# A change to a kernel

A Trainium2 kernel in Tile. Each change is traced through the code before it is run; then its result is given, and at the end why.

## The inputs

From the reference program:

~~~python
D_MODEL = 1024
BATCH = 1
SEQ = 256
DEPTH = 1
A_HEADS = 8
A_HEAD_DIM = 64
A_WIDTH = A_HEADS * A_HEAD_DIM
MOBA_BLOCK = 256
MOBA_TOPK = 3
MOBA_Q_CHUNK = 32
B_HEADS = 8
B_NOPE = 64
B_ROPE = 32
B_V = 64
B_WIDTH = B_HEADS * B_V
Q_LORA = 256
KV_LORA = 128
MLA_Q_BLOCK = 128
PEER_HEADS = 8
PEER_NKEYS = 128
PEER_EXPERTS = PEER_NKEYS * PEER_NKEYS
PEER_HALF = 128
PEER_QDIM = 2 * PEER_HALF
PEER_TOPK = 16
PEER_TOKEN_CHUNK = 128
ROPE_THETA = 10000.0
RMS_EPS = 1e-6
IN_WIDTHS = (A_WIDTH, A_WIDTH, A_WIDTH, Q_LORA, KV_LORA, B_ROPE, D_MODEL, D_MODEL)
IN_TOTAL = 3 * A_WIDTH + Q_LORA + KV_LORA + B_ROPE + 2 * D_MODEL
kernel_name = "hybrid_moba_mla_peer_block"
_drawn_inputs = setup_inputs
def setup_inputs(seed: int = 0) -> dict:
    key = jax.random.key(seed)
    ks = jax.random.split(key, 20)
    f32 = jnp.float32
    L = DEPTH
    def nrm(k, shape, scale):
        return jax.random.normal(k, shape, f32) * scale
    def gain(k, shape):
        return 1.0 + 0.02 * jax.random.normal(k, shape, f32)
    x = jax.random.normal(ks[0], (BATCH, SEQ, D_MODEL), f32)
    positions = jnp.broadcast_to(jnp.arange(SEQ, dtype=jnp.int32), (BATCH, SEQ))
    return {
        "x": x,
        "positions": positions,
        "mix_norm_g": gain(ks[1], (L, D_MODEL)),
        "w_in": nrm(ks[2], (L, D_MODEL, IN_TOTAL), D_MODEL ** -0.5),
        "q_norm_g": gain(ks[3], (L, Q_LORA)),
        "w_q_up": nrm(ks[4], (L, Q_LORA, B_HEADS * (B_NOPE + B_ROPE)), Q_LORA ** -0.5),
        "kv_norm_g": gain(ks[5], (L, KV_LORA)),
        "w_kv_up": nrm(ks[6], (L, KV_LORA, B_HEADS * (B_NOPE + B_V)), KV_LORA ** -0.5),
        "w_branch_a": nrm(ks[7], (L, A_WIDTH, D_MODEL), A_WIDTH ** -0.5),
        "w_branch_b": nrm(ks[8], (L, B_WIDTH, D_MODEL), B_WIDTH ** -0.5),
        "w_out": nrm(ks[9], (L, D_MODEL, D_MODEL), D_MODEL ** -0.5),
        "ffn_norm_g": gain(ks[10], (L, D_MODEL)),
        "w_peer_query": nrm(ks[11], (L, D_MODEL, PEER_HEADS * PEER_QDIM), D_MODEL ** -0.5),
        "peer_sub_keys_1": nrm(ks[12], (L, PEER_HEADS, PEER_NKEYS, PEER_HALF), PEER_HALF ** -0.5),
        "peer_sub_keys_2": nrm(ks[13], (L, PEER_HEADS, PEER_NKEYS, PEER_HALF), PEER_HALF ** -0.5),
        "peer_expert_u": nrm(ks[14], (L, PEER_EXPERTS, D_MODEL), D_MODEL ** -0.5),
        "peer_expert_v": nrm(ks[15], (L, PEER_EXPERTS, D_MODEL), (PEER_HEADS * PEER_TOPK) ** -0.5),
        "final_norm_g": gain(ks[16], (D_MODEL,)),
    }
def setup_inputs(seed=0):
    import zlib
    import numpy as np
    out = dict(_drawn_inputs(seed))
    spreads = {}
    factors = {'mix_norm_g': 8.0,
     'q_norm_g': 8.0,
     'kv_norm_g': 8.0,
     'ffn_norm_g': 45.906,
     'final_norm_g': 8.203}
    for name, (base, spread) in spreads.items():
        noise = np.random.default_rng([zlib.crc32(name.encode()), seed]).standard_normal(out[name].shape)
        drawn = base * np.exp(spread * noise) if base else spread * noise
        out[name] = __import__('jax').numpy.asarray(drawn.astype(out[name].dtype))
    for name, factor in factors.items():
        out[name] = (out[name] * factor).astype(out[name].dtype)
    return out
~~~

## The kernel

This version passes the check below. Parts that the changes do not touch are left out, as marked.

~~~python
import math
from contextlib import ExitStack
import ml_dtypes
import numpy as np
import concourse.bass as bass
import concourse.tile as tile
from concourse import mybir
from concourse._compat import with_exitstack
F32 = mybir.dt.float32
F32R = mybir.dt.float32r
BF = mybir.dt.bfloat16
U32 = mybir.dt.uint32
I32 = mybir.dt.int32
AF = mybir.ActivationFunctionType
OP = mybir.AluOpType
AX = mybir.AxisListType
P = 128
T = 256
NT = 2
D = 1024
ND = 8
H = 8
EPS = 1e-6
NEG = -1.0e30
NA = 7
NCAND = 16 + 8 * NA + 8
CHUNKS = (416, 512, 512, 512, 512, 512, 512, 512)
SCALE_A = 1.0 / math.sqrt(64)
SCALE_B = 1.0 / math.sqrt(96)
NLA = 14
NLA1 = 7
C_ID, C_FREQ, C_W = 0, 128, 176
B_ID, B_MASK, B_I16, B_IOTA, B_W = 0, 128, 384, 640, 1664
@with_exitstack
def block_kernel(ctx, tc, consts, constb, pos, x, g_mix, g_ffn, g_fin, w_in, g_q, w_qup, g_kv, w_kvup,
                 w_ba, w_bb, w_out, w_pq, keys, exp_u, exp_v, out):
    nc = tc.nc
    V, S, G, PE = nc.vector, nc.scalar, nc.gpsimd, nc.tensor
    ctx.enter_context(tc.manual_schedule())
    per = ctx.enter_context(tc.tile_pool(name="per", bufs=1))
    wp = ctx.enter_context(tc.tile_pool(name="wp", bufs=4))
    ps = ctx.enter_context(tc.tile_pool(name="ps", bufs=1, space=bass.MemoryType.PSUM))
    dram = ctx.enter_context(tc.tile_pool(name="dram", bufs=1, space=bass.MemoryType.DRAM))
    def acc():
        return ps.tile([P, 512], F32, name="acc", tag="acc", bufs=4)
    def sct():
        return ps.tile([P, 512], F32, name="sc", tag="sc", bufs=2)
    def trt():
        return ps.tile([P, 512], F32, name="tr", tag="tr", bufs=2)
    units = []
    def add(ap, w):
        units.append((ap, w))
        return len(units) - 1
    def flat_units(t, off, n, w):
        return [add(t[:, off + u * w: off + (u + 1) * w], w) for u in range(n)]
    def chunk_units(c):
        return flat_units(w_in, sum(CHUNKS[:c]) * 8, 4, 2 * CHUNKS[c])
    U_C = {c: chunk_units(c) for c in range(3)}
    U_QUP = flat_units(w_qup, 0, 2, 768)
    U_KVUP = flat_units(w_kvup, 0, 1, 1024)
    for c in range(3, 8):
        U_C[c] = chunk_units(c)
    U_BA = [flat_units(w_ba, 2048 * hf, 2, 1024) for hf in range(2)]
    U_BB = [flat_units(w_bb, 2048 * hf, 2, 1024) for hf in range(2)]
    U_OUT = {}
# ... lines 66 to 70 left out
    U_Q, U_U, U_V = {}, {}, {}
    def add_q(h):
        for c in range(2 * h, 2 * h + 2):
            units.append((w_pq[c * P:(c + 1) * P, :], 1024))
            U_Q[c] = len(units) - 1
    def add_u(j):
        units.append((exp_u[j], 1024))
        U_U[j] = len(units) - 1
    for h in range(H):
        add_q(h)
    for j in range(NLA):
        add_u(j)
    for j in range(P):
        if j + NLA < P:
            add_u(j + NLA)
        units.append((exp_v[:, j, :], 1024))
        U_V[j] = len(units) - 1
    lo_eng = {i: True for c in range(4, 8) for i in U_C[c]}
    lo_eng.update({i: True for hf in range(2) for i in U_BA[hf]})
    lo_eng.update({U_Q[i]: True for i in range(16)})
    lo_eng.update({U_U[j]: True for j in range(NLA + 1)})
    raw, split = {}, {}
    state = {"dma": 0, "split": 0, "end": len(units), "cap": U_V[0]}
    def emit_dma():
        i = state["dma"]
        if i >= state["end"]:
            return
        ap, w = units[i]
        raw[i] = wp.tile([P, 1024], F32, name="raw")
        nc.sync.dma_start(raw[i][:, :w], ap)
        state["dma"] += 1
    def emit_split():
        i = state["split"]
        if i >= state["end"]:
            return
        while state["dma"] <= min(i + 3, state["cap"] - 1):
            emit_dma()
        ap, w = units[i]
        r = raw.pop(i)
        hi = wp.tile([P, 1024], F32R, name="hi")
        lo = wp.tile([P, 1024], F32R, name="lo")
        S.activation(hi[:, :w], r[:, :w], AF.Copy)
        e = G if lo_eng.get(i) else V
        e.tensor_tensor(lo[:, :w], r[:, :w], hi[:, :w].bitcast(F32), op=OP.subtract)
        split[i] = (hi, lo)
        state["split"] += 1
    def wget(i, ahead=2):
        while state["split"] <= min(i + ahead, state["cap"] - 1):
            emit_split()
        return split.pop(i)
    def mm3(o, sh, sl, mh, ml, start, stop):
        PE.matmul(o, sh, mh, start=start, stop=False)
        PE.matmul(o, sh, ml, start=False, stop=False)
        PE.matmul(o, sl, mh, start=False, stop=stop)
    cst = per.tile([P, C_W], F32, name="cst")
    ident = cst[:, C_ID:C_ID + P]
    cb = per.tile([P, B_W], BF, name="cb")
    identb = cb[:, B_ID:B_ID + P]
    maskb = cb[:, B_MASK:B_MASK + 2 * P]
    i16b = cb[:, B_I16:B_I16 + 256].rearrange("p (a k) -> p a k", a=16)
    iota8 = cb[:, B_IOTA:B_IOTA + 1024].rearrange("p (n t) -> p n t", t=8)
    small = per.tile([P, 64], F32, name="small")
    nc.gpsimd.memset(small[:, 63:64], -0.5)
    h2h = per.tile([P, ND, T], F32R, name="h2h")
    h2l = per.tile([P, ND, T], F32R, name="h2l")
    ijT = per.tile([P, 2, T], BF, name="ijT")
    gT = per.tile([P, T], F32, name="gT")
    x2d = dram.tile([T, D], F32, name="x2d")
    p1 = ExitStack()
    pb = p1.enter_context(tc.tile_pool(name="pb", bufs=1))
    def n4(name):
        return pb.tile([P, 1024], F32, name=name, tag="n4", bufs=8)
    def t8(name):
        return pb.tile([P, 8, T], F32R, name=name, tag="t8", bufs=4)
    xt = [n4("x0"), n4("x1")]
    gb = n4("gb")
    for hf in range(2):
        cs = slice(hf * 512, (hf + 1) * 512)
        nc.sync.dma_start(xt[0][:, cs], x[0:P, cs])
        nc.sync.dma_start(gb[:, cs], g_mix[:, cs].to_broadcast([P, 512]))
    nc.scalar.dma_start(cst, consts)
    emit_dma()
    nc.sync.dma_start(xt[1], x[P:2 * P, :])
    for _ in range(3):
        emit_dma()
    posi = pb.tile([P, NT], I32, name="posi")
    nc.gpsimd.dma_start(posi, pos)
    gqb = pb.tile([P, 384], F32, name="gqb")
    nc.gpsimd.dma_start(gqb[:, :256], g_q.to_broadcast([P, 256]))
    nc.gpsimd.dma_start(gqb[:, 256:], g_kv.to_broadcast([P, 128]))
    nc.gpsimd.dma_start(cb, constb)
    def rsqrt_mean(ss, n):
        G.tensor_scalar(ss, ss, 1.0 / n, EPS, op0=OP.mult, op1=OP.add)
        G.tensor_tensor(ss, ss, small[:, 63:64], op=OP.pow)
    def quad_T(src, dh, dl, t, b0, nb=4, scale=None, ps_=trt):
        tr = ps_()
        for b in range(nb):
            PE.transpose(tr[:, b * P:(b + 1) * P], src[:, b * P:(b + 1) * P], ident)
        tv = tr[:, :nb * P].rearrange("p (b n) -> p b n", b=nb)
        dst = (slice(None), slice(b0, b0 + nb), slice(t * P, (t + 1) * P))
        if scale is None:
            S.activation(dh[dst], tv, AF.Copy)
            V.tensor_tensor(dl[dst], tv, dh[dst].bitcast(F32), op=OP.subtract)
        else:
            S.activation(dh[dst], tv, AF.Copy, scale=scale)
            V.scalar_tensor_tensor(dl[dst], tv, scale, dh[dst].bitcast(F32), op0=OP.mult, op1=OP.subtract)
    hTh, hTl = t8("hTh"), t8("hTl")
    xg = [n4("xg") for _ in range(NT)]
    def gain_mul(t):
        for hf in range(2):
            cs = slice(hf * 512, (hf + 1) * 512)
            V.tensor_tensor(xg[t][:, cs], xt[t][:, cs], gb[:, cs], op=OP.mult)
    def gain_T(t):
        if t == 1:
            gain_mul(1)
        for hf in range(2):
            quad_T(xg[t][:, hf * 512:(hf + 1) * 512], hTh, hTl, t, 4 * hf)
        if t == 1:
            emit_split()
    gain_mul(0)
    rs1 = [small[:, t:t + 1] for t in range(NT)]
    def row_scales():
        for t in range(NT):
            junk = n4("junk")
            S.activation(junk, xt[t], AF.Square, accum_out=rs1[t])
            rsqrt_mean(rs1[t], D)
    def step(ids, u, nd, w, th, tl, tiles, before=None):
        hi, lo = wget(ids[u], 0 if before else 2)
        n = 2 if nd > 1 else 1
        for t in range(NT):
            if before:
                before(t)
            sl = slice(t * P, (t + 1) * P)
            for k in range(n):
                db = n * u + k
                mm3(tiles[t][:, :w], th[:, db, sl], tl[:, db, sl],
                    hi[:, k * w:(k + 1) * w], lo[:, k * w:(k + 1) * w], db == 0, db == nd - 1)
    def chunk(c, between=()):
        tiles = [acc(), acc()]
        for u in range(4):
            step(U_C[c], u, ND, CHUNKS[c], hTh, hTl, tiles, before=gain_T if c == u == 0 else None)
            if u < len(between):
                between[u]()
        return tiles
    def rope(dst, src, cs, sn, nh, half):
        tc_ = pb.tile([P, 512], F32, name="rc", tag="rc", bufs=2)
        ts_ = pb.tile([P, 512], F32, name="rs", tag="rs", bufs=2)
        w = nh * 2 * half
        sh = [P, nh, 2, half]
        s4 = src.rearrange("p h (z f) -> p h z f", z=2)
        V.tensor_tensor(tc_[:, :w].rearrange("p (h z f) -> p h z f", h=nh, z=2), s4,
                        cs[:, None, None, :].to_broadcast(sh), op=OP.mult)
        V.tensor_tensor(ts_[:, :w].rearrange("p (h z f) -> p h z f", h=nh, z=2), s4,
                        sn[:, None, None, :].to_broadcast(sh), op=OP.mult)
        c3 = tc_[:, :w].rearrange("p (h z) -> p h z", h=nh)
        s3 = ts_[:, :w].rearrange("p (h z) -> p h z", h=nh)
        G.tensor_tensor(dst[:, :, :half], c3[:, :, :half], s3[:, :, half:], op=OP.subtract)
        G.tensor_tensor(dst[:, :, half:], c3[:, :, half:], s3[:, :, :half], op=OP.add)
    posf = pb.tile([P, NT], F32, name="posf")
    V.tensor_copy(posf, posi)
    ang = pb.tile([P, NT, 48], F32, name="ang")
    kk = pb.tile([P, NT, 48], F32, name="kk")
    arg = pb.tile([P, 2, NT, 48], F32, name="arg")
    trig = pb.tile([P, 2, NT, 48], F32, name="trig")
    trs = pb.tile([P, 2, NT, 32], F32, name="trs")
    def angles():
        for t in range(NT):
            V.tensor_scalar(ang[:, t], cst[:, C_FREQ:C_FREQ + 48], posf[:, t:t + 1], None, op0=OP.mult)
        MAGIC = 1.5 * 2.0 ** 23
        C1 = 6.28125
        C2 = float(np.float32(np.round((2 * math.pi - C1) * 2 ** 20) / 2 ** 20))
        C3 = 2 * math.pi - C1 - C2
        for w in range(2):
# ... lines 244 to 253 left out
    def sines():
        S.activation(trig, arg, AF.Sin)
        for t in range(NT):
            V.tensor_scalar(trs[:, :, t], trig[:, :, t, :32], rs1[t], None, op0=OP.mult)
    lat = chunk(0, (lambda: None, row_scales, angles))
    sines()
    cTh = pb.tile([P, 3, T], F32R, name="cTh")
    cTl = pb.tile([P, 3, T], F32R, name="cTl")
    kpe = pb.tile([P, NT, 32], F32, name="kpe")
    cn = [n4("cn"), n4("cn")]
    def latent_sums(t):
        c = cn[t]
        S.activation(c[:, :416], lat[t][:, :416], AF.Copy, scale=rs1[t])
        for k, (a, b) in enumerate(((0, 256), (256, 384))):
            ss = small[:, 4 + 2 * t + k:5 + 2 * t + k]
            S.activation(c[:, 512 + a:512 + b], c[:, a:b], AF.Square, accum_out=ss)
            rsqrt_mean(ss, b - a)
    def latent_norm(t):
        c = cn[t]
        for k, (a, b) in enumerate(((0, 256), (256, 384))):
            ss = small[:, 4 + 2 * t + k:5 + 2 * t + k]
            V.scalar_tensor_tensor(c[:, 512 + a:512 + b], c[:, a:b], ss, gqb[:, a:b], op0=OP.mult, op1=OP.mult)
        rope(kpe[:, t:t + 1, :], c[:, None, 384:416], trig[:, 0, t, 32:48], trig[:, 1, t, 32:48], 1, 16)
# ... lines 277 to 279 left out
    qaT = pb.tile([P, 4, T], F32, name="qaT", tag="t4", bufs=4)
    kaT = pb.tile([P, 4, T], F32, name="kaT", tag="t4", bufs=4)
    def qa_evac(tiles, which):
        for t in range(NT):
            rope(qk_n[t][:, which * 512:(which + 1) * 512].rearrange("p (h z) -> p h z", h=H),
                 tiles[t].rearrange("p (h z) -> p h z", h=H), trs[:, 0, t], trs[:, 1, t], H, 32)
    def qa_T(which, dst):
        for t in range(NT):
            tr = trt()
            for b in range(4):
                PE.transpose(tr[:, b * P:(b + 1) * P],
                             qk_n[t][:, which * 512 + b * P:which * 512 + (b + 1) * P], ident)
            S.activation(dst[:, :, t * P:(t + 1) * P], tr.rearrange("p (b n) -> p b n", b=4), AF.Copy)
# ... lines 293 to 301 left out
    vb = [pb.tile([P, 512], F32, name="vb", tag="v", bufs=4) for _ in range(NT)]
    va = [pb.tile([P, 512], F32, name="va", tag="v", bufs=4) for _ in range(NT)]
    for hf in range(2):
        tiles = [acc(), acc()]
        hi, lo = wget(U_QUP[hf])
# ... lines 307 to 316 left out
    hi, lo = wget(U_KVUP[0])
# ... lines 318 to 332 left out
        S.activation(va[t], vps[t], AF.Copy, scale=rs1[t])
    qbT = t8("qbT")
    kbT = t8("kbT")
    def mla_T(src, dst, t, hf):
        tr = acc()
        for b in range(4):
            h = 4 * hf + b
            PE.transpose(tr[:96, b * P:(b + 1) * P], src[t][:, h * 96:(h + 1) * 96], ident)
        V.tensor_copy(dst.bitcast(F32)[:96, 4 * hf:4 * hf + 4, t * P:(t + 1) * P],
                      tr[:96].rearrange("p (b n) -> p b n", b=4))
    mla_steps = [(s, d, t, hf) for s, d in ((qb_n, qbT), (kb_n, kbT)) for t in range(NT) for hf in range(2)]
    ya = pb.tile([P, NT, 512], F32, name="ya", tag="y", bufs=2)
    yb = pb.tile([P, NT, 512], F32, name="yb", tag="y", bufs=2)
# ... lines 346 to 351 left out
    live = {}
    def att_a(i):
# ... lines 354 to 358 left out
        st = pb.tile([P, 8], F32, name="st", tag="st", bufs=4)
# ... lines 360 to 362 left out
        p = pb.tile([P, 384], F32, name="p", tag="p", bufs=2)
        S.activation(p[:, :128], s[:, 256:384], AF.Exp, bias=st[:, 2:3], scale=sc, accum_out=st[:, 4:5])
        S.activation(p[:, 128:], s[:, :256], AF.Exp, bias=st[:, 3:4], scale=sc, accum_out=st[:, 5:6])
        live[i] = (p, st)
    def att_b(i):
        p, st = live[i]
        tr = trt()
        for b in range(3):
            PE.transpose(tr[:, b * P:(b + 1) * P], p[:, b * P:(b + 1) * P], ident)
        pt = pb.tile([P, 384], F32, name="pt", tag="pt", bufs=2)
        V.tensor_copy(pt, tr[:, :384])
        live[i] = (pt, st, tr)
    def att_c(i):
        q, k, v, h, sc, y = heads[i]
        pt, st, tr = live.pop(i)
        hs = slice(h * 64, (h + 1) * 64)
        PE.matmul(tr[:, 384:448], pt[:, :128], v[0][:, hs], start=True, stop=True)
        PE.matmul(tr[:, 448:512], pt[:, 128:256], v[0][:, hs], start=True, stop=False)
        PE.matmul(tr[:, 448:512], pt[:, 256:384], v[1][:, hs], start=False, stop=True)
        V.reciprocal(st[:, 6:8], st[:, 4:6])
        V.tensor_tensor(y[:, :, hs], tr[:, 384:512].rearrange("p (t z) -> p t z", t=2),
                        st[:, 6:8, None].to_broadcast([P, 2, 64]), op=OP.mult)
    tg = [[pb.tile([P, 1024], F32, name=f"tg{g}{t}") for t in range(NT)] for g in range(2)]
# ... lines 386 to 388 left out
    def y_T(y, g, t):
        if t == 0:
            yT[g] = [pb.tile([P, 4, T], F32R, name=f"yT{g}{k}", tag="t4", bufs=4) for k in range(2)]
        quad_T(y[:, t], yT[g][0], yT[g][1], t, 0, ps_=acc)
    def gate_gen(c):
        tiles = [acc(), acc()]
        for u in range(4):
            step(U_C[4 + c], u, ND, 512, hTh, hTl, tiles)
            if u == 3:
                for t in range(NT):
                    S.activation(tg[c // 2][t][:, (c % 2) * 512:(c % 2 + 1) * 512], tiles[t], AF.Tanh,
                                 scale=rsh[:, t:t + 1])
            yield
    def branch_gen(g, hf):
        tiles = [acc(), acc()]
        cs = slice(hf * 512, (hf + 1) * 512)
        for u in range(2):
            step((U_BA, U_BB)[g][hf], u, 4, 512, yT[g][0], yT[g][1], tiles)
            if u == 1:
                for t in range(NT):
                    V.scalar_tensor_tensor(tg[g][t][:, cs], tg[g][t][:, cs], 1.0, tiles[t], op0=OP.add, op1=OP.mult)
                    if g == 1:
                        V.tensor_tensor(tg[1][t][:, cs], tg[1][t][:, cs], tg[0][t][:, cs], op=OP.add)
            yield
    def fillers():
        for c in range(4):
            yield from gate_gen(c)
        for hf in range(2):
            yield from branch_gen(0, hf)
    fill = fillers()
    def filler():
        next(fill, None)
    NHD = 2 * H
# ... lines 422 to 439 left out
    def merge_T(hf):
        for t in range(NT):
            quad_T(tg[1][t][:, hf * 512:(hf + 1) * 512], mTh, mTl, t, 4 * hf, scale=0.5)
    for _ in branch_gen(1, 0):
        pass
# ... lines 445 to 447 left out
    for _ in bb1:
        pass
    gb = n4("gb2")
    nc.gpsimd.dma_start(gb, g_ffn.to_broadcast([P, D]))
    wo = [[acc(), acc()], [acc(), acc()]]
    for hf in range(2):
        for u in range(2):
# ... lines 455 to 460 left out
    def residual(t, hf):
        cs = slice(hf * 512, (hf + 1) * 512)
        V.tensor_tensor(x2[t][:, cs], wo[hf][t], xt[t][:, cs], op=OP.add)
        S.activation(hg[t][:, cs], x2[t][:, cs], AF.Square, accum_out=ss2[:, 2 * hf + t:2 * hf + t + 1])
        ss = ss2[:, t:t + 1]
        if hf == 0:
            G.tensor_scalar(ss, ss, 1.0 / D, EPS, op0=OP.mult, op1=OP.add)
        else:
            V.scalar_tensor_tensor(ss, ss2[:, 2 + t:3 + t], 1.0 / D, ss, op0=OP.mult, op1=OP.add)
            G.tensor_tensor(ss, ss, small[:, 63:64], op=OP.pow)
    def h2_scale(t):
        for hf in range(2):
            cs = slice(hf * 512, (hf + 1) * 512)
            V.scalar_tensor_tensor(hg[t][:, cs], x2[t][:, cs], ss2[:, t:t + 1], gb[:, cs], op0=OP.mult, op1=OP.mult)
    wl = {(hf, u): wget(U_OUT[hf, 2 + u], 0) for hf in range(2) for u in range(2)}
    for t in range(NT):
        sl = slice(t * P, (t + 1) * P)
        for hf in range(2):
            for k in range(4):
                hi, lo = wl[hf, k // 2]
                cs = slice((k % 2) * 512, (k % 2 + 1) * 512)
                mm3(wo[hf][t], mTh[:, 4 + k, sl], mTl[:, 4 + k, sl], hi[:, cs], lo[:, cs], False, k == 3)
            residual(t, hf)
            if (t, hf) == (0, 1):
                emit_split()
            if (t, hf) == (1, 0):
                h2_scale(0)
# ... lines 488 to 492 left out
    for t in range(NT):
        nc.sync.dma_start(x2d[t * P:(t + 1) * P, :], x2[t])
    p1.close()
    mp = ctx.enter_context(tc.tile_pool(name="mp", bufs=1))
    gm = mp.tile([P, P, T], F32, name="gm")
    at = [0]
    def temp(cols):
        a = at[0]
        n = -(-cols // T)
        at[0] = a + n
        return gm[:, P - a - n:P - a, :].rearrange("p a b -> p (a b)")[:, :cols]
    HG = H // 2
    BT = [(t, g) for t in range(NT) for g in range(2)]
    def chk(ap):
        return ap.rearrange("p (c h k) -> p c h k", c=2, h=HG)
    kt = temp(2 * H * P).rearrange("p (c n) -> p c n", n=P)
    nc.sync.dma_start(kt, keys)
    mval = {b: chk(temp(P)) for b in BT}
    midx = {b: chk(temp(P).bitcast(U32)) for b in BT}
    cand = {b: temp(HG * NCAND).rearrange("p (h c) -> p h c", h=HG) for b in BT}
    bpos = {b: temp(HG * 16).bitcast(U32).rearrange("p (h k) -> p h k", h=HG) for b in BT}
    best = [temp(P).rearrange("p (h k) -> p h k", h=H) for _ in range(NT)]
    dec = {b: temp(6 * 64).rearrange("p (c k) -> p c k", c=6) for b in BT}
    oh = temp(1024).bitcast(BF).rearrange("p (h a k) -> p h a k", h=H, a=16)
    ix = {b: temp(P).bitcast(BF).rearrange("p (h z) -> p h z", z=2) for b in BT}
    ab = temp(64).bitcast(BF).rearrange("p (c h k) -> p c h k", c=2, h=HG)
    rep = [temp(P) for _ in range(2)]
    sel = [temp(3 * P).rearrange("p (c k) -> p c k", c=3) for _ in range(NT)]
    def gelu_pool(name):
        return mp.tile([P, T], F32, name=name, tag="s1", bufs=8)
    def u_mm(j):
        hi, lo = wget(U_U[j])
        s = sct()
        so = s[:, :T]
        for b in range(ND):
            bs = slice(b * P, (b + 1) * P)
            PE.matmul(so, hi[:, bs], h2h[:, b, :], start=b == 0, stop=False)
            PE.matmul(so, hi[:, bs], h2l[:, b, :], start=False, stop=False)
            PE.matmul(so, lo[:, bs], h2h[:, b, :], start=False, stop=b == ND - 1)
        return so
    def la_block(j):
        so = u_mm(j)
        S.activation(gm[:, j, :], so, AF.Gelu)
    qs = {}
    def query(n):
        hi, lo = wget(U_Q[n])
        q = sct()
        for b in range(ND):
            bs = slice(b * P, (b + 1) * P)
            PE.matmul(q[:, :T], hi[:, bs], h2h[:, b, :], start=b == 0, stop=False)
            PE.matmul(q[:, :T], hi[:, bs], h2l[:, b, :], start=False, stop=False)
            PE.matmul(q[:, :T], lo[:, bs], h2h[:, b, :], start=False, stop=b == ND - 1)
        qs[n] = mp.tile([P, T], F32, name="qt", tag="s1", bufs=8)
        S.activation(qs[n], q[:, :T], AF.Copy)
    def scores(n):
        s = acc()[:, :T].rearrange("p (t n) -> p t n", t=NT)
        qt = qs.pop(n)
        for t in range(NT):
            PE.matmul(s[:, t, :], qt[:, t * P:(t + 1) * P], kt[:, n, :], start=True, stop=True)
        g, r = divmod(n // 2, HG)
        top16([(mval[t, g][:, n % 2, r, :], midx[t, g][:, n % 2, r, :], s[:, t, :], rep[t]) for t in range(NT)])
    def top16(jobs):
        n = range(len(jobs))
        for val, idx, src, r in jobs:
            V.max(val[:, 0:8], src)
        for val, idx, src, r in jobs:
            V.match_replace(r, val[:, 0:8], src, -3.0e38)
        for val, idx, src, r in jobs:
            V.max_index(idx[:, 0:8], val[:, 0:8], src)
        for val, idx, src, r in jobs:
            V.max(val[:, 8:16], r)
        for val, idx, src, r in jobs:
            V.max_index(idx[:, 8:16], val[:, 8:16], r)
    def candidates(b):
        m, c = mval[b], cand[b]
        E = V if b[1] else G
        E.tensor_tensor(c[:, :, 0:16], m[:, 0, :, 0:1].to_broadcast([P, HG, 16]), m[:, 1], op=OP.add)
        E.tensor_tensor(c[:, :, 16:16 + 8 * NA].rearrange("p h (a b) -> p h a b", a=NA),
                        m[:, 0, :, 1:1 + NA, None].to_broadcast([P, HG, NA, 8]),
                        m[:, 1, :, None, 0:8].to_broadcast([P, HG, NA, 8]), op=OP.add)
        E.tensor_tensor(c[:, :, 16 + 8 * NA:], m[:, 0, :, 1 + NA:16],
                        m[:, 1, :, 0:1].to_broadcast([P, HG, 8]), op=OP.add)
        S.activation(ix[b], midx[b].rearrange("p c h k -> p (c h k)")[:, :, None].to_broadcast([P, P, 2]), AF.Copy)
    def retrieve_top(b):
        t, g = b
        c, pos = cand[b], bpos[b]
        bs = best[t][:, g * HG:(g + 1) * HG]
        for h in range(0, HG, 2):
            top16([(bs[:, h + k, :], pos[:, h + k, :], c[:, h + k, :], rep[k][:, :NCAND]) for k in range(2)])
        kc = slice(g * 64, (g + 1) * 64)
        V.tensor_tensor(sel[t][:, 2, kc].rearrange("p (h k) -> p h k", h=HG), bs,
                        bs[:, :, 0:1].to_broadcast([P, HG, 16]), op=OP.subtract)
    def retrieve_idx(b):
        t, g = b
        pos, d = bpos[b], dec[b]
        pf = pos.rearrange("p h k -> p (h k)")
        kc = slice(g * 64, (g + 1) * 64)
        V.tensor_scalar(d[:, 0].bitcast(U32), pf, 3, None, op0=OP.logical_shift_right)
        V.tensor_scalar(d[:, 1].bitcast(U32), pf, 7, None, op0=OP.bitwise_and)
        V.tensor_copy(d[:, 4], pf)
        V.tensor_copy(d[:, 3], d[:, 0].bitcast(U32))
        V.tensor_copy(d[:, 5], d[:, 1].bitcast(U32))
        V.tensor_scalar(d[:, 0], d[:, 3], 1.0, 8.0, op0=OP.is_equal, op1=OP.mult)
        V.scalar_tensor_tensor(d[:, 5], d[:, 4], 15.5 + 8 * NA, d[:, 5], op0=OP.is_lt, op1=OP.mult)
        V.tensor_scalar(d[:, 3], d[:, 3], -1.0, 0.0, op0=OP.add, op1=OP.max)
        V.tensor_tensor(ab[:, 1].rearrange("p h k -> p (h k)"), d[:, 5], d[:, 0], op=OP.add)
        V.scalar_tensor_tensor(ab[:, 0].rearrange("p h k -> p (h k)"), d[:, 4], -float(8 + 8 * NA), d[:, 3],
                               op0=OP.add, op1=OP.max)
        abv = ab.rearrange("p c h k -> p (c h) k")
        V.tensor_tensor(oh, abv[:, :, None, :].to_broadcast([P, H, 16, 16]),
                        i16b[:, None, :, :].to_broadcast([P, H, 16, 16]), op=OP.is_equal)
        o2 = oh.rearrange("p h a (k z) -> p (h a) k z", z=2)
        V.tensor_tensor(o2, o2, ix[b][:, :, None, :].to_broadcast([P, P, 8, 2]), op=OP.mult)
        n = 8
        while n > 1:
            V.tensor_tensor(oh[:, :, :n], oh[:, :, :n], oh[:, :, n:2 * n], op=OP.add)
            n //= 2
        o4 = oh.rearrange("p (c h) a k -> p c h a k", c=2)
        V.tensor_tensor(sel[t][:, 0:2, kc].rearrange("p c (h k) -> p c h k", h=HG),
                        o4[:, :, :, 0], o4[:, :, :, 1], op=OP.add)
    def index_T(t):
        tr = trt()
        for k in range(2):
            PE.transpose(tr[:, k * P:(k + 1) * P], sel[t][:, k], ident)
        S.activation(ijT[:, :, t * P:(t + 1) * P], tr[:, :2 * P].rearrange("p (k n) -> p k n", k=2), AF.Copy)
    def gate_exp(t):
        S.activation(sel[t][:, 2], sel[t][:, 2], AF.Exp)
    def gate_sums(t):
        e = sel[t][:, 2].rearrange("p (h k) -> p h k", h=H)
        sm = small[:, 16 + 8 * t:24 + 8 * t]
        V.tensor_reduce(sm, e, AX.X, OP.add)
        V.reciprocal(sm, sm)
        V.tensor_tensor(e, e, sm[:, :, None].to_broadcast([P, H, 16]), op=OP.mult)
    def gate_T(t):
        tr = trt()
        PE.transpose(tr[:, :P], sel[t][:, 2], ident)
        S.activation(gT[:, t * P:(t + 1) * P], tr[:, :P], AF.Copy)
    la = [0]
    def more_la(n):
        for _ in range(n):
            if la[0] < NLA:
                la_block(la[0])
                la[0] += 1
    for n in range(2 * H):
        query(n)
        if n:
            scores(n - 1)
        if n == H + 2:
            for t in range(NT):
                candidates((t, 0))
        if n in (H + 3, H + 6):
            retrieve_top(((n - H) // 6, 0))
            retrieve_idx(((n - H) // 6, 0))
    more_la(1)
    scores(2 * H - 1)
    more_la(NLA1 - 1)
    candidates((0, 1))
    candidates((1, 1))
    retrieve_top((0, 1))
    retrieve_idx((0, 1))
    retrieve_top((1, 1))
    more_la(NLA - 2 - la[0])
    index_T(0)
    while state["split"] < state["cap"]:
        emit_split()
    for t in range(NT):
        gate_exp(t)
    more_la(1)
    for t in range(NT):
        gate_sums(t)
    NB = 8
    NG = T // NB
    ohb, ohf, gps = {}, {}, {}
    def onehot(q):
        if q >= NG:
            return
        ts_ = slice(q * NB, (q + 1) * NB)
        o = wp.tile([P, 2, P, NB], BF, name="ob", tag="hi")
        V.tensor_tensor(o, ijT[:, :, None, ts_].to_broadcast([P, 2, P, NB]),
                        iota8[:, None].to_broadcast([P, 2, P, NB]), op=OP.is_equal)
        oi = wp.tile([P, NB, P], F32, name="oi", tag="raw")
        S.activation(oi, o[:, 0].rearrange("p n t -> p t n"), AF.Copy)
        ohb[q] = o, oi
    def weigh(q):
        if q >= NG:
            return
        ts_ = slice(q * NB, (q + 1) * NB)
        o, oi = ohb.pop(q)
        oj = wp.tile([P, NB, P], F32, name="oj", tag="lo")
        (V if q % 3 == 2 else G).tensor_tensor(oj, o[:, 1].rearrange("p n t -> p t n"),
                                               gT[:, ts_, None].to_broadcast([P, NB, P]), op=OP.mult)
        ohf[q] = oi, oj
    def scatter(q):
        oi, oj = ohf.pop(q)
        for half in range(2):
            g = acc().rearrange("p (t n) -> p t n", t=4)
            for k in range(4):
                PE.matmul(g[:, k, :], oi[:, 4 * half + k, :], oj[:, 4 * half + k, :], start=True, stop=True)
            gps[q, half] = g
    def place(q):
        if q < 0:
            return
        for half in range(2):
            t0 = q * NB + 4 * half
            gv = gps.pop((q, half)).rearrange("p t n -> p n t")
            V.tensor_tensor(gm[:, :NLA, t0:t0 + 4], gm[:, :NLA, t0:t0 + 4], gv[:, :NLA, :], op=OP.mult)
            S.activation(gm[:, NLA:, t0:t0 + 4], gv[:, NLA:, :], AF.Copy)
    onehot(0)
    more_la(NLA)
    for t in range(NT):
        gate_T(t)
    onehot(1)
    weigh(0)
    retrieve_idx((1, 1))
    for q in range(NG):
        if q == 1:
            index_T(1)
        onehot(q + 2)
        weigh(q + 1)
        scatter(q)
        place(q - 1)
    place(NG - 1)
    state["cap"] = len(units)
    av = {}
    def u_step(j):
        so = u_mm(j)
        gl = gelu_pool("gl")
        S.activation(gl, so, AF.Gelu)
        V.tensor_tensor(gm[:, j, :], gm[:, j, :], gl, op=OP.mult)
    def a_split(j):
        ah = mp.tile([P, T], F32R, name="ah", tag="s1", bufs=8)
        al = mp.tile([P, T], F32R, name="al", tag="s1", bufs=8)
        S.activation(ah, gm[:, j, :], AF.Copy)
        V.tensor_tensor(al, gm[:, j, :], ah.bitcast(F32), op=OP.subtract)
        av[j] = (ah, al)
    yo = [[acc(), acc()], [acc(), acc()]]
    def v_mm(j, t, halves=(0, 1)):
        hi, lo, ah, al = vv[j]
        sl = slice(t * P, (t + 1) * P)
        for w in range(2):
            for hf in halves:
                cs = slice(hf * 512, (hf + 1) * 512)
                PE.matmul(yo[t][hf], ah[:, sl], (hi, lo)[w][:, cs], start=j == 0 and w == 0, stop=False)
        for hf in halves:
            cs = slice(hf * 512, (hf + 1) * 512)
            PE.matmul(yo[t][hf], al[:, sl], hi[:, cs], start=False, stop=j == P - 1)
    vv = {}
    LAST = 3
    for j in range(P):
        if j + NLA < P:
            u_step(j + NLA)
        if j == 0:
            a_split(0)
        if j + 1 < P:
            a_split(j + 1)
        vv[j] = (*wget(U_V[j]), *av.pop(j))
        if j < P - LAST:
            for t in range(NT):
                v_mm(j, t)
            del vv[j]
    xr = [wp.tile([P, 1024], F32, name="xr", tag="raw") for _ in range(NT)]
    gf = wp.tile([P, 1024], F32, name="gf", tag="raw")
    for t in range(NT):
        nc.sync.dma_start(xr[t], x2d[t * P:(t + 1) * P, :])
    nc.sync.dma_start(gf, g_fin.to_broadcast([P, D]))
    xo = wp.tile([P, 1024], F32, name="xo", tag="raw")
    ssf = small[:, 40:44]
    def closing(t, hf):
        cs = slice(hf * 512, (hf + 1) * 512)
        V.tensor_tensor(xr[t][:, cs], xr[t][:, cs], yo[t][hf], op=OP.add)
        S.activation(xo[:, cs], xr[t][:, cs], AF.Square, accum_out=ssf[:, 2 * hf + t:2 * hf + t + 1])
        ss = ssf[:, t:t + 1]
        if hf == 0:
            G.tensor_scalar(ss, ss, 1.0 / D, EPS, op0=OP.mult, op1=OP.add)
        else:
            V.scalar_tensor_tensor(ss, ssf[:, 2 + t:3 + t], 1.0 / D, ss, op0=OP.mult, op1=OP.add)
            G.tensor_tensor(ss, ss, small[:, 63:64], op=OP.pow)
    def finish(t):
        for hf in range(2):
            cs = slice(hf * 512, (hf + 1) * 512)
            V.scalar_tensor_tensor(xr[t][:, cs], xr[t][:, cs], ssf[:, t:t + 1], gf[:, cs], op0=OP.mult, op1=OP.mult)
            nc.sync.dma_start(out[t * P:(t + 1) * P, cs], xr[t][:, cs])
    for j in range(P - LAST, P):
        v_mm(j, 0)
# ... lines 777 to 784 left out
    finish(1)
_OUTS = [((T, D), 'float32')]
def _constants():
    c = np.zeros((P, C_W), np.float32)
    c[:, C_ID:C_ID + P] = np.eye(P)
    for o, dim in ((0, 64), (32, 32)):
        f = np.float32(10000.0) ** (-np.arange(0, dim, 2, dtype=np.float32) / np.float32(dim))
        c[:, C_FREQ + o:C_FREQ + o + dim // 2] = f.astype(np.float32)
    b = np.zeros((P, B_W), np.float32)
    b[:, B_ID:B_ID + P] = np.eye(P)
    b[:, B_MASK:B_MASK + 2 * P] = np.where(np.arange(2 * P)[None, :] % P <= np.arange(P)[:, None], 0.0, NEG)
    b[:, B_I16:B_I16 + 256] = np.repeat(np.arange(16), 16)
    b[:, B_IOTA:B_IOTA + 1024] = np.repeat(np.arange(P), 8)
    return c, b.astype(ml_dtypes.bfloat16)
def _layout(x, positions, mix_norm_g, w_in, q_norm_g, w_q_up, kv_norm_g, w_kv_up, w_branch_a, w_branch_b,
            w_out, ffn_norm_g, w_peer_query, peer_sub_keys_1, peer_sub_keys_2, peer_expert_u,
            peer_expert_v, final_norm_g):
    def halves(a, nd, n):
        a = np.asarray(a)[0].reshape(nd, P, 2, n)
        return a.transpose(1, 2, 0, 3).reshape(P, 2 * nd * n)
    c32, c16 = _constants()
    w = np.asarray(w_in)[0]
    edges = {0: 1536, 1: 0, 2: 512, 3: 1024, 4: 1952, 5: 2464, 6: 2976, 7: 3488}
    wi = np.concatenate([w[:, edges[c]:edges[c] + n].reshape(8, P, n).transpose(1, 0, 2).reshape(P, 8 * n)
                         for c, n in enumerate(CHUNKS)], axis=1)
    wq = np.asarray(w_peer_query)[0].reshape(8, P, 16, P).transpose(2, 1, 0, 3).reshape(16 * P, 1024)
    k1, k2 = np.asarray(peer_sub_keys_1)[0], np.asarray(peer_sub_keys_2)[0]
    kt = np.stack([k1, k2], axis=1).transpose(3, 0, 1, 2).reshape(P, 16, P)
    u = np.asarray(peer_expert_u)[0].reshape(P, P, 8, P).transpose(1, 3, 2, 0).reshape(P, P, 1024)
    v = np.asarray(peer_expert_v)[0].reshape(P, P, 1024)
    return {
        "consts": c32,
        "constb": c16,
        "pos": np.asarray(positions).reshape(NT, P).T,
        "x": np.asarray(x)[0],
        "g_mix": np.asarray(mix_norm_g),
        "g_ffn": np.asarray(ffn_norm_g),
        "g_fin": np.asarray(final_norm_g)[None],
        "w_in": wi,
        "g_q": np.asarray(q_norm_g),
        "w_qup": halves(w_q_up, 2, 384),
        "g_kv": np.asarray(kv_norm_g),
        "w_kvup": np.asarray(w_kv_up)[0],
        "w_ba": halves(w_branch_a, 4, 512),
        "w_bb": halves(w_branch_b, 4, 512),
        "w_out": halves(w_out, 8, 512),
        "w_pq": wq,
        "keys": kt,
        "exp_u": u,
        "exp_v": v,
    }
def kernel(**inputs):
# ... lines 837 to 842 left out
    for name, a in _layout(**inputs).items():
        a = np.ascontiguousarray(a)
        arrays[f"in_{name}_dram"] = a
        args.append(nc.dram_tensor(f"in_{name}_dram", a.shape, _mybir.dt.from_np(a.dtype), kind="ExternalInput").ap())
    for i, (shape, dtype) in enumerate(_OUTS):
        dt = _mybir.dt.from_np(np.dtype(dtype))
        args.append(nc.dram_tensor(f"out_{i}_dram", shape, dt, kind="ExternalOutput").ap())
    with _tile.TileContext(nc) as tc:
        block_kernel(tc, *args)
    r = _run(nc, [arrays], core_ids=[0])
    return r.results[0]["out_0_dram"].reshape(1, T, D)
~~~

## The check

Each version is built for the chip and then run in the instruction-level simulator with its race detector on. The run must end, and the outputs must be finite and agree with the reference within bounds. A version can fail by a data race, a semaphore race, a deadlock, NaN or inf, wrong values, a read of memory that it has not written, or a refusal by the build. The simulator fills memory that was never written with NaN and refuses most reads of bytes that still belong to an earlier tile. Tile gives a tile its slot at its first write; tiles of one tag take their slots in the order in which the code first writes them, while other ready work may be reordered; a deadlock over slots is found when the kernel is built. The race detector takes semaphore waits and drains, with what follows from them, as order. Queue order serves between TensorE's matmuls and transposes, except in the row-tile case below; on another engine it does not order a compute instruction's write after an earlier compute instruction's read, whatever the distance. It also counts as data races, when nothing orders them, two engines on one PSUM bank and 32-partition quadrant, reads included; two matmuls from different row tiles of one tiling mode into one bank and quadrant; and two Pool instructions in which different Q7 cores both read or both write the same 16 partitions, the cores being counted from each operand's start partition. A wait on an engine's compute instruction covers its earlier compute instructions. Most reads of SBUF or PSUM bytes last written under another tensor's name are refused, padding included.

## Change 1, to the kernel above

~~~diff
--- before.py
+++ after.py
@@ -27,10 +27,12 @@
 CHUNKS = (416, 512, 512, 512, 512, 512, 512, 512)
 SCALE_A = 1.0 / math.sqrt(64)
 SCALE_B = 1.0 / math.sqrt(96)
-NLA = 14
-NLA1 = 7
+NLA1 = 30
+NB = 2
+NG = T // 4
+NLA = NLA1 + NG
 C_ID, C_FREQ, C_W = 0, 128, 176
-B_ID, B_MASK, B_I16, B_IOTA, B_W = 0, 128, 384, 640, 1664
+B_ID, B_MASK, B_I16, B_IOTA, B_W = 0, 128, 384, 640, 640 + 128 * NB
 @with_exitstack
 def block_kernel(ctx, tc, consts, constb, pos, x, g_mix, g_ffn, g_fin, w_in, g_q, w_qup, g_kv, w_kvup,
                  w_ba, w_bb, w_out, w_pq, keys, exp_u, exp_v, out):
@@ -88,9 +90,9 @@
     lo_eng = {i: True for c in range(4, 8) for i in U_C[c]}
     lo_eng.update({i: True for hf in range(2) for i in U_BA[hf]})
     lo_eng.update({U_Q[i]: True for i in range(16)})
-    lo_eng.update({U_U[j]: True for j in range(NLA + 1)})
+    lo_eng.update({U_U[j]: True for j in range(NLA1 - 2)})
     raw, split = {}, {}
-    state = {"dma": 0, "split": 0, "end": len(units), "cap": U_V[0]}
+    state = {"dma": 0, "split": 0, "end": len(units)}
     def emit_dma():
         i = state["dma"]
         if i >= state["end"]:
@@ -103,7 +105,7 @@
         i = state["split"]
         if i >= state["end"]:
             return
-        while state["dma"] <= min(i + 3, state["cap"] - 1):
+        while state["dma"] <= min(i + 3, state["end"] - 1):
             emit_dma()
         ap, w = units[i]
         r = raw.pop(i)
@@ -115,7 +117,7 @@
         split[i] = (hi, lo)
         state["split"] += 1
     def wget(i, ahead=2):
-        while state["split"] <= min(i + ahead, state["cap"] - 1):
+        while state["split"] <= min(i + ahead, state["end"] - 1):
             emit_split()
         return split.pop(i)
     def mm3(o, sh, sl, mh, ml, start, stop):
@@ -128,7 +130,7 @@
     identb = cb[:, B_ID:B_ID + P]
     maskb = cb[:, B_MASK:B_MASK + 2 * P]
     i16b = cb[:, B_I16:B_I16 + 256].rearrange("p (a k) -> p a k", a=16)
-    iota8 = cb[:, B_IOTA:B_IOTA + 1024].rearrange("p (n t) -> p n t", t=8)
+    iota = cb[:, B_IOTA:B_IOTA + 128 * NB].rearrange("p (n t) -> p n t", t=NB)
     small = per.tile([P, 64], F32, name="small")
     nc.gpsimd.memset(small[:, 63:64], -0.5)
     h2h = per.tile([P, ND, T], F32R, name="h2h")
@@ -136,6 +138,7 @@
     ijT = per.tile([P, 2, T], BF, name="ijT")
     gT = per.tile([P, T], F32, name="gT")
     x2d = dram.tile([T, D], F32, name="x2d")
+    gld = dram.tile([NLA, P, T], F32, name="gld")
     p1 = ExitStack()
     pb = p1.enter_context(tc.tile_pool(name="pb", bufs=1))
     def n4(name):
@@ -519,7 +522,7 @@
     rep = [temp(P) for _ in range(2)]
     sel = [temp(3 * P).rearrange("p (c k) -> p c k", c=3) for _ in range(NT)]
     def gelu_pool(name):
-        return mp.tile([P, T], F32, name=name, tag="s1", bufs=8)
+        return mp.tile([P, T], F32, name=name, tag="gl", bufs=4)
     def u_mm(j):
         hi, lo = wget(U_U[j])
         s = sct()
@@ -530,10 +533,20 @@
             PE.matmul(so, hi[:, bs], h2l[:, b, :], start=False, stop=False)
             PE.matmul(so, lo[:, bs], h2h[:, b, :], start=False, stop=b == ND - 1)
         return so
+    held = []
+    def spill():
+        while held:
+            k, g = held.pop()
+            nc.sync.dma_start(gld[k], g)
     def la_block(j):
         so = u_mm(j)
-        S.activation(gm[:, j, :], so, AF.Gelu)
+        gl = gelu_pool("gl")
+        S.activation(gl, so, AF.Gelu)
+        spill()
+        held.append((j, gl))
     qs = {}
+    p2 = ExitStack()
+    qp = p2.enter_context(tc.tile_pool(name="qp", bufs=1))
     def query(n):
         hi, lo = wget(U_Q[n])
         q = sct()
@@ -542,7 +555,7 @@
             PE.matmul(q[:, :T], hi[:, bs], h2h[:, b, :], start=b == 0, stop=False)
             PE.matmul(q[:, :T], hi[:, bs], h2l[:, b, :], start=False, stop=False)
             PE.matmul(q[:, :T], lo[:, bs], h2h[:, b, :], start=False, stop=b == ND - 1)
-        qs[n] = mp.tile([P, T], F32, name="qt", tag="s1", bufs=8)
+        qs[n] = qp.tile([P, T], F32, name="qt", bufs=4)
         S.activation(qs[n], q[:, :T], AF.Copy)
     def scores(n):
         s = acc()[:, :T].rearrange("p (t n) -> p t n", t=NT)
@@ -645,83 +658,88 @@
             retrieve_idx(((n - H) // 6, 0))
     more_la(1)
     scores(2 * H - 1)
-    more_la(NLA1 - 1)
+    p2.close()
     candidates((0, 1))
     candidates((1, 1))
-    retrieve_top((0, 1))
-    retrieve_idx((0, 1))
-    retrieve_top((1, 1))
-    more_la(NLA - 2 - la[0])
-    index_T(0)
-    while state["split"] < state["cap"]:
-        emit_split()
+    for t in range(NT):
+        retrieve_top((t, 1))
+        retrieve_idx((t, 1))
+    more_la(NLA1 - 3 - la[0])
     for t in range(NT):
         gate_exp(t)
+        gate_sums(t)
+    for t in range(NT):
+        index_T(t)
     more_la(1)
     for t in range(NT):
-        gate_sums(t)
-    NB = 8
-    NG = T // NB
+        gate_T(t)
+    p3 = ExitStack()
+    op = p3.enter_context(tc.tile_pool(name="op", bufs=2))
     ohb, ohf, gps = {}, {}, {}
     def onehot(q):
-        if q >= NG:
+        if q >= T // NB:
             return
         ts_ = slice(q * NB, (q + 1) * NB)
-        o = wp.tile([P, 2, P, NB], BF, name="ob", tag="hi")
-        V.tensor_tensor(o, ijT[:, :, None, ts_].to_broadcast([P, 2, P, NB]),
-                        iota8[:, None].to_broadcast([P, 2, P, NB]), op=OP.is_equal)
-        oi = wp.tile([P, NB, P], F32, name="oi", tag="raw")
-        S.activation(oi, o[:, 0].rearrange("p n t -> p t n"), AF.Copy)
-        ohb[q] = o, oi
+        o = op.tile([P, P, NB], BF, name="ob")
+        V.tensor_tensor(o, ijT[:, 0, None, ts_].to_broadcast([P, P, NB]), iota, op=OP.is_equal)
+        oj = op.tile([P, NB, P], F32, name="oj")
+        V.tensor_tensor(oj, ijT[:, 1, ts_, None].to_broadcast([P, NB, P]),
+                        iota[:, None, :, 0].to_broadcast([P, NB, P]), op=OP.is_equal)
+        ohb[q] = o, oj
     def weigh(q):
-        if q >= NG:
+        if q >= T // NB:
             return
-        ts_ = slice(q * NB, (q + 1) * NB)
-        o, oi = ohb.pop(q)
-        oj = wp.tile([P, NB, P], F32, name="oj", tag="lo")
-        (V if q % 3 == 2 else G).tensor_tensor(oj, o[:, 1].rearrange("p n t -> p t n"),
-                                               gT[:, ts_, None].to_broadcast([P, NB, P]), op=OP.mult)
+        o, oj = ohb.pop(q)
+        oi = op.tile([P, NB, P], F32, name="oi")
+        for k in range(NB):
+            S.activation(oi[:, k, :], o[:, :, k], AF.Copy, scale=gT[:, q * NB + k:q * NB + k + 1])
         ohf[q] = oi, oj
     def scatter(q):
         oi, oj = ohf.pop(q)
-        for half in range(2):
-            g = acc().rearrange("p (t n) -> p t n", t=4)
-            for k in range(4):
-                PE.matmul(g[:, k, :], oi[:, 4 * half + k, :], oj[:, 4 * half + k, :], start=True, stop=True)
-            gps[q, half] = g
+        if q % 2 == 0:
+            gps[q // 2] = acc().rearrange("p (t n) -> p t n", n=P)
+        for k in range(NB):
+            PE.matmul(gps[q // 2][:, q % 2 * NB + k, :], oi[:, k, :], oj[:, k, :], start=True, stop=True)
     def place(q):
         if q < 0:
             return
-        for half in range(2):
-            t0 = q * NB + 4 * half
-            gv = gps.pop((q, half)).rearrange("p t n -> p n t")
-            V.tensor_tensor(gm[:, :NLA, t0:t0 + 4], gm[:, :NLA, t0:t0 + 4], gv[:, :NLA, :], op=OP.mult)
-            S.activation(gm[:, NLA:, t0:t0 + 4], gv[:, NLA:, :], AF.Copy)
+        gv = gps.pop(q).rearrange("p t n -> p n t")
+        dst = gm[:, :, q * 4:(q + 1) * 4]
+        if q % 2:
+            S.activation(dst, gv, AF.Copy)
+        else:
+            V.tensor_copy(dst, gv)
     onehot(0)
-    more_la(NLA)
-    for t in range(NT):
-        gate_T(t)
     onehot(1)
     weigh(0)
-    retrieve_idx((1, 1))
+    more_la(1)
     for q in range(NG):
-        if q == 1:
-            index_T(1)
-        onehot(q + 2)
-        weigh(q + 1)
-        scatter(q)
+        for k in range(2):
+            weigh(2 * q + k + 1)
+            scatter(2 * q + k)
+            onehot(2 * q + k + 2)
+        more_la(1)
         place(q - 1)
+    more_la(NLA)
     place(NG - 1)
-    state["cap"] = len(units)
-    av = {}
+    spill()
+    p3.close()
+    vp = ctx.enter_context(tc.tile_pool(name="vp", bufs=6))
+    av, rl = {}, {}
     def u_step(j):
         so = u_mm(j)
         gl = gelu_pool("gl")
         S.activation(gl, so, AF.Gelu)
         V.tensor_tensor(gm[:, j, :], gm[:, j, :], gl, op=OP.mult)
+    def reload(j):
+        if j < NLA:
+            rl[j] = mp.tile([P, T], F32, name="rl", tag="gl", bufs=4)
+            nc.sync.dma_start(rl[j], gld[j])
     def a_split(j):
-        ah = mp.tile([P, T], F32R, name="ah", tag="s1", bufs=8)
-        al = mp.tile([P, T], F32R, name="al", tag="s1", bufs=8)
+        if j < NLA:
+            V.tensor_tensor(gm[:, j, :], gm[:, j, :], rl.pop(j), op=OP.mult)
+        ah = vp.tile([P, T], F32R, name="ah", tag="s1")
+        al = vp.tile([P, T], F32R, name="al", tag="s1")
         S.activation(ah, gm[:, j, :], AF.Copy)
         V.tensor_tensor(al, gm[:, j, :], ah.bitcast(F32), op=OP.subtract)
         av[j] = (ah, al)
@@ -738,24 +756,29 @@
             PE.matmul(yo[t][hf], al[:, sl], hi[:, cs], start=False, stop=j == P - 1)
     vv = {}
     LAST = 3
+    reload(0)
+    reload(1)
     for j in range(P):
+        if j == 0:
+            a_split(0)
         if j + NLA < P:
             u_step(j + NLA)
-        if j == 0:
-            a_split(0)
         if j + 1 < P:
             a_split(j + 1)
+        reload(j + 2)
         vv[j] = (*wget(U_V[j]), *av.pop(j))
         if j < P - LAST:
             for t in range(NT):
                 v_mm(j, t)
             del vv[j]
-    xr = [wp.tile([P, 1024], F32, name="xr", tag="raw") for _ in range(NT)]
-    gf = wp.tile([P, 1024], F32, name="gf", tag="raw")
+    def spent(k):
+        return gm[:, 4 * k:4 * k + 4, :].rearrange("p a b -> p (a b)")
+    xr = [spent(t) for t in range(NT)]
+    gf = spent(2)
     for t in range(NT):
         nc.sync.dma_start(xr[t], x2d[t * P:(t + 1) * P, :])
     nc.sync.dma_start(gf, g_fin.to_broadcast([P, D]))
-    xo = wp.tile([P, 1024], F32, name="xo", tag="raw")
+    xo = spent(3)
     ssf = small[:, 40:44]
     def closing(t, hf):
         cs = slice(hf * 512, (hf + 1) * 512)
@@ -794,7 +817,7 @@
     b[:, B_ID:B_ID + P] = np.eye(P)
     b[:, B_MASK:B_MASK + 2 * P] = np.where(np.arange(2 * P)[None, :] % P <= np.arange(P)[:, None], 0.0, NEG)
     b[:, B_I16:B_I16 + 256] = np.repeat(np.arange(16), 16)
-    b[:, B_IOTA:B_IOTA + 1024] = np.repeat(np.arange(P), 8)
+    b[:, B_IOTA:B_IOTA + 128 * NB] = np.repeat(np.arange(P), NB)
     return c, b.astype(ml_dtypes.bfloat16)
 def _layout(x, positions, mix_norm_g, w_in, q_norm_g, w_q_up, kv_norm_g, w_kv_up, w_branch_a, w_branch_b,
             w_out, ffn_norm_g, w_peer_query, peer_sub_keys_1, peer_sub_keys_2, peer_expert_u,
~~~

### Trace

1. The diff, in order.
 - Constants: NLA1 = 30, NB = 2, NG = 64, NLA = 94; B_W falls from 1664 to 896 columns.
 - `lo_eng`: U units 0..27 split on Pool. `cap` is replaced by `end`.
 - `iota` becomes [P,128,2]. New DRAM tile `gld` is [94,128,256].
 - `gelu_pool` uses tag "gl" with 4 slots. `la_block` writes `gl` and spills it; `qt` moves to pool `qp` with 4 slots.
 - Retrieval is reordered, and all index and gate transposes come before the scatter.
 - Pool `op` (2 slots each) holds ob, oj, oi. `weigh` moves to ScalarE. One `acc` bank serves two sub-steps, and `place` writes all 128 rows of `gm`.
 - Pool `vp` holds ah/al in 6 slots. `reload` brings spilled gelus back.
 - `xr`, `gf`, `xo` move from wp to rows 0..15 of `gm`. The host iota shrinks.

2. SBUF bytes per partition.
 - wp: 3 tags × 4 × 4096 = 49152. gm: 131072. h2h and h2l: 16384. ijT 1024, gT 1024, cb 1792, cst 704, small 256. Sum: 201408.
 - "gl" adds 4096, giving 205504.
 - Peaks on top of that: qp 4096 → 209600. op 2 × (512 + 1024 + 1024) = 5120 → 210624. vp 6144 → 211648.
 - The Trainium skill gives about 208 KiB usable, so about 1,200 bytes are left.
 - The old phase had cb 3328 and s1 8192, total 211136; growth is 512 bytes. Phase 1 shrinks by the cb saving.
 - It fits on the printed tiles. No left-out line can be checked for another `per` tile.

3. Are units split in the order in which they are wanted?
 - The order is Q0..15, U0..93, then U94, V0, U95, V1, ..., U127, V33, V34, ..., V127.
 - `more_la` counts: 1; then 30−3−1 = 26, giving 27; then 28; then 29 before the loop. The 64 trips give 93, and `more_la(NLA)` runs only block 93.
 - `wget(U93)` splits through V0. It holds U94 and V0 afterwards, and the ob/oi/oj tiles no longer take hi/raw/lo slots, so the removed cap has nothing left to protect.
 - Middle trip j = 10: `wget(U104)` holds U104, V10, U105; `wget(V10)` adds V11, whose slot was V9's. V9's matmuls were issued on the trip before.
 - Last trips: V125, V126, V127 are held, three of four slots. On these trips no slot waits on a later instruction.
 - No printed line still reads `state["cap"]`.

4. Can the spill lose or mix data, or close a cycle?
 - `la_block(j)` writes gl j, then issues `nc.sync.dma_start(gld[k], g)` for j−1, then holds j. At j = 0 nothing is spilled.
 - At most two gl tiles are live without an issued spill. gl j takes the slot of j−4, whose DMA was issued during block j−3.
 - SP meets weight DMAs and spills in one order. Each waits only on work written earlier, such as a gelu or a split.
 - The final `spill()` writes gld[93], so all 94 rows are written.

5. Is `gld` read after it lands?
 - The Trainium skill warns that two DMAs on one queue are not ordered and that the first one's semaphore is needed.
 - `gld` is a pool tile accessed by name, so the tracked read-after-write between `dma_start(gld[k], g)` and `dma_start(rl[j], gld[j])` yields that wait. Both accesses name the whole row j. This closes.

6. Do the reloads match their uses?
 - Before the loop: rl0, rl1. j = 0: `a_split(0)` pops rl0, `u_step(94)` takes a gl slot and consumes it, `a_split(1)` pops rl1, `reload(2)`.
 - j = 33 is the last `u_step` (127). j = 91 reloads 93; j = 92 pops it. `a_split(94)` skips the pop, and row 94 was multiplied by `u_step(94)` at j = 0.
 - Every row is therefore multiplied by its gelu exactly once, and at most three of the four slots are live.

7. Slots for ah/al: each j takes two of six. At j = 126, `a_split(127)` needs the pair of 124, whose `v_mm` calls were issued at j = 124. Pairs 125, 126, 127 then fill the six exactly, and nothing else asks for s1.

8. Do the one-hot pools deadlock?
 - Start: ob0, ob1, oj0, oj1, then oi0.
 - Sub-step 0: weigh(1) takes oi slot 1; scatter(0) reads oi0 and oj0; onehot(2) takes ob slot 0, freed by weigh(0), and oj slot 0, freed by scatter(0).
 - Sub-step 1: weigh(2) takes the slot of oi0. The middle repeats this.
 - End: onehot(127) comes at q = 62, k = 1; weigh(127) at q = 63, k = 0; scatter(127) at k = 1; 128 and above return at once.
 - No tile is requested before its predecessor's last reader is issued.

9. Are the values the same?
 - `iota[p,n,t]` = n by `np.repeat(np.arange(P), NB)`. ob[p,n,t] tests i of token t, and `iota[:, None, :, 0]` gives n for oj.
 - oi = one-hot(i) × gT of token qNB+k, through `scale=`, a [P,1] operand. That is legal for ACTIVATE, and the Copy of 1 or 0 times g is plain.
 - The product is still sum of g·[i]·[j], with i on PSUM partitions.
 - `q % 2 * NB + k` parses as (q%2)·2+k: columns 0,1 then 2,3 of the same bank. `place(q)` writes tokens 4q..4q+3, matching sub-steps 2q and 2q+1.

10. Does the second `start=True` in a bank damage the first half? The Trainium skill says that it clears bits of the bank and not data. Each column block is a single matmul with no later accumulation, so nothing is lost.

11. PSUM banks: `place(q-1)` reads another tile than the one scatter fills. acc rotates through 4 banks, u_mm has the sc banks, tr has the last 2. `yo` takes all four acc banks and is first written after the last places. Two live tiles never share a bank, and reuse waits for the reader.

12. Does `place` overwrite scratch still wanted?
 - The temps take 8+4+4+8+4+2+8+4+4+1+2+4 = 53 rows, 75..127. Old la rows in `gm` no longer exist.
 - All readers (`scores`, `candidates`, retrieve, `gate_exp`, `gate_sums`, index_T, gate_T) are written before the first `place`, and they are views of the same tile, so the write is held for them.
 - Both `gate_sums` follow both `retrieve_top((t,1))`; gT and ijT are complete before onehot(0).
 - The 64 places write every token of every row before any `a_split`, so no scratch bits or unwritten bytes are read.

13. Queries: qs[n] and qs[n−1] are live, two of four slots. `p2.close()` follows scores(15), the last reader. The region is then written fresh by op tiles, each in full before its read; vp likewise after `p3.close()`.

14. The tail: xr = rows 0..7, gf = 8..11, xo = 12..15. Their last readers are `a_split(0..15)`; the DMAs are written after the loop, on the same tile name. Row 127 is outside these views. closing and finish slice [P,1024] views. Lines 777 to 784 are left out, but they are unchanged.

15. Operand legality: Pool gets only SBUF operands (lo splits, candidates). The PSUM copies in `place` run on ScalarE and VectorE with one PSUM input. Every VectorE operand pair starts at partition 0, so the quadrant hazard does not arise.

16. Weighing. No slot cycle, wrong index or unwritten read was found. The riskiest new access is the read of gld[j] on the queue that wrote it, closed by the tracked dependency of the DRAM tile `gld` and its completion wait. The next risk is the spare SBUF, about 1,200 bytes. The forecast is that the version passes.

Verdict before the run: it passes the check (chance of passing: 86 in 100).

### Result

The version passed the check.

## Why change 1 passed

A near version deadlocked:

~~~text
DeadlockException: Deadlock detected!
Tile al_10697 (needed by I-10699, InstTensorTensor from kernel.py::730) is waiting for a slot of tag 's1' of pool 'mp' (bufs=5); all of that tag's slots are held by ah_10670, ah_10689, ah_10696, al_10671, al_10690.
If the tiles on a line above must be live at the same time, raise bufs= for their tag or give some of them another tag.
  line 859, in kernel: with _tile.TileContext(nc) as tc:
~~~

From that version to this one (the hunks that bear on the fault; 9 others are left out):

~~~diff
--- before.py
+++ after.py
@@ -686,30 +697,33 @@
     def scatter(q):
         oi, oj = ohf.pop(q)
-        g = acc().rearrange("p (t n) -> p t n", t=NB)
+        if q % 2 == 0:
+            gps[q // 2] = acc().rearrange("p (t n) -> p t n", n=P)
         for k in range(NB):
-            PE.matmul(g[:, k, :], oi[:, k, :], oj[:, k, :], start=True, stop=True)
-        gps[q] = g
+            PE.matmul(gps[q // 2][:, q % 2 * NB + k, :], oi[:, k, :], oj[:, k, :], start=True, stop=True)
     def place(q):
         if q < 0:
             return
         gv = gps.pop(q).rearrange("p t n -> p n t")
-        dst = gm[:, :, q * NB:(q + 1) * NB]
-        if q % 3 == 2:
+        dst = gm[:, :, q * 4:(q + 1) * 4]
+        if q % 2:
             S.activation(dst, gv, AF.Copy)
         else:
             V.tensor_copy(dst, gv)
     onehot(0)
-    more_la(1)
     onehot(1)
     weigh(0)
     more_la(1)
     for q in range(NG):
-        scatter(q)
-        onehot(q + 2)
-        if q % 2:
-            more_la(1)
-        weigh(q + 1)
+        for k in range(2):
+            weigh(2 * q + k + 1)
+            scatter(2 * q + k)
+            onehot(2 * q + k + 2)
+        more_la(1)
         place(q - 1)
+    more_la(NLA)
     place(NG - 1)
+    spill()
+    p3.close()
+    vp = ctx.enter_context(tc.tile_pool(name="vp", bufs=6))
     av, rl = {}, {}
     def u_step(j):
@@ -720,11 +734,11 @@
     def reload(j):
         if j < NLA:
-            rl[j] = mp.tile([P, T], F32, name="rl", tag="gl", bufs=3)
+            rl[j] = mp.tile([P, T], F32, name="rl", tag="gl", bufs=4)
             nc.sync.dma_start(rl[j], gld[j])
     def a_split(j):
         if j < NLA:
             V.tensor_tensor(gm[:, j, :], gm[:, j, :], rl.pop(j), op=OP.mult)
-        ah = mp.tile([P, T], F32R, name="ah", tag="s1", bufs=5)
-        al = mp.tile([P, T], F32R, name="al", tag="s1", bufs=5)
+        ah = vp.tile([P, T], F32R, name="ah", tag="s1")
+        al = vp.tile([P, T], F32R, name="al", tag="s1")
         S.activation(ah, gm[:, j, :], AF.Copy)
         V.tensor_tensor(al, gm[:, j, :], ah.bitcast(F32), op=OP.subtract)
~~~

The tightest new count is the tail of the V phase. `vv[j]` keeps each pair until `v_mm` has been written, and `if j < P - LAST` with `LAST = 3` defers pairs 125, 126 and 127. All three pairs therefore live at once: three `ah` and three `al`, six tiles of tag `s1`. `vp = ctx.enter_context(tc.tile_pool(name="vp", bufs=6))` gives exactly six, and nothing else in `vp` uses the tag. The kernel before the change had eight.

The near version took `ah` and `al` from `mp` with `tag="s1", bufs=5`. Its message shows three `ah` and two `al` holding all five slots while another `al` waits at the `InstTensorTensor`. The message does not name j. The ids (10670/10671, 10689/10690, then 10696 and the wanted 10697) fit pairs 125, 126 and 127, likely: a wide gap where `v_mm` of 124 was written, a narrow one where it was skipped. The deferred matmuls that would free a slot come after the loop, and `manual_schedule` keeps them on PE behind `v_mm(127, 0)`, which reads the `al` that is waiting, so the wait could not end.

The deciding rule comes from the message: tiles that must be live at the same time need that many slots. Other pools also fit: `wp` holds V125 to V127 in four slots, and two `gl` slots await a spill out of four.

The trace in hindsight. The forecast was right. Step 7 decided it: pairs 125, 126 and 127 "fill the six exactly", the same count that the near version missed by one. The SBUF sum recounts to 211648 bytes, about 1,200 under the limit, and the scratch to 53 rows. The pass settles, for build and simulator, the space doubt of step 2, which could not see every `per` tile, and the reload doubt of step 5, which rested on Tile's dependency tracking. Step 16 ranked the `gld` read and the SBUF margin as riskiest and left out the zero-spare `s1` count. Step 14 rested partly on left-out tail lines. Behaviour on the chip is not run.

To carry over. When a change gives a tag fewer slots or its own pool, count the tiles live at once in the loop's last trips, where deferred work such as `LAST = 3` keeps extra pairs alive, and compare that with `bufs`.
